# A change to a kernel

A Trainium2 kernel in Tile for eight cores. Each change is traced through the code before it is run; then its result is given, and at the end why.

## The inputs

From the reference program:

~~~python
D_MODEL = 1024
BATCH = 1
SEQ = 4096
DEPTH = 1
HEAD_DIM = 64
ATTN_WIDTH = D_MODEL // 2
N_ATTN_HEADS = ATTN_WIDTH // HEAD_DIM
SG_WIDTH = D_MODEL // 2
SG_GROUP_DIM = 64
N_SG_GROUPS = SG_WIDTH // SG_GROUP_DIM
SG_CHUNK = 128
MEM_WIDTH = D_MODEL // 2
N_MEM_HEADS = 4
MEM_HEAD_DIM = MEM_WIDTH // N_MEM_HEADS
N_MEM = 256
D_MIX = ATTN_WIDTH + SG_WIDTH + MEM_WIDTH
IN_WIDTHS = (ATTN_WIDTH, ATTN_WIDTH, ATTN_WIDTH, ATTN_WIDTH,
             2 * SG_WIDTH, SG_WIDTH,
             MEM_WIDTH, MEM_WIDTH)
IN_WIDTH = sum(IN_WIDTHS)
DILATED_CONFIGS = ((128, 1), (512, 4), (2048, 16))
BAND_BLOCK = 64
N_REL_BUCKETS = 32
REL_MAX_DISTANCE = 1024
EPS = 1e-6
NEG_BIG = -1e30
kernel_name = "hybrid_dilated_sgu_memory_layer"
_first_inputs = setup_float32
_narrow_inputs = setup_float32
~~~

The reference program's inputs, by name, type and shape, before any split over the cores:

~~~text
x: bfloat16 [1, 4096, 1024]
mem: bfloat16 [1, 256, 1024]
norm_g: bfloat16 [1, 1024]
mem_norm_g: bfloat16 [1, 1024]
w_in: bfloat16 [1, 1024, 4608]
sg_ln_g: bfloat16 [1, 512]
sg_ln_b: bfloat16 [1, 512]
sg_w: bfloat16 [1, 8, 128, 128]
sg_b: bfloat16 [1, 8, 128]
w_mem_kv: bfloat16 [1, 1024, 1024]
w_out: bfloat16 [1, 1536, 1024]
rel_bias: bfloat16 [32, 8]
final_norm_g: bfloat16 [1024]
~~~

## The kernel

This version passes the check below.

~~~python
import math
from contextlib import ExitStack
import ml_dtypes
import numpy as np
import concourse.bass as bass
from concourse import mybir
from concourse.libnrt import PhysicalAddress, get_dma_mask_from_physical, logical_to_physical_core_id
F32 = mybir.dt.float32
BF = mybir.dt.bfloat16
ACT = mybir.ActivationFunctionType
ALU = mybir.AluOpType
AX = mybir.AxisListType
BIG = 1.0e30
BRK, LATE = -1.0, -2.0
GROUPS = [list(range(8))]
CFG = ((1, 1, 32), (4, 4, 8), (16, 16, 2))
def input_shard_spec():
    all8 = ("core_a", "core_b", "hbm")
    return {"rel_bias": (None, all8), "w_mem_kv": (None, None, all8)}
def _bucket(rel):
    half, max_exact = 16, 8
    ret = (rel > 0).astype(np.int32) * half
    n = np.abs(rel)
    large = max_exact + (np.log(np.maximum(n, 1).astype(np.float32) / max_exact)
                         / math.log(1024 / max_exact) * (half - max_exact)).astype(np.int32)
    large = np.minimum(large, half - 1)
    return (ret + np.where(n < max_exact, n, large)).astype(np.int32)
def _onehot():
    oh = np.zeros((32, 3 * 129), np.float32)
    rel = np.arange(129) - 64
    for c, (d, _, _) in enumerate(CFG):
        b = _bucket(rel * d)
        oh[b, c * 129 + np.arange(129)] = 1.0
    return oh
def kernel(tc, ins, outs):
    ET = mybir.EngineType
    with tc.manual_schedule(engines={ET.PE, ET.DVE, ET.Activation, ET.SP, ET.Pool}):
        _body(tc, ins, outs)
def send_rows(tc, cc, ogs, ob, sems):
    w = 1024 // len(ogs)
    for arm in tc.SwitchCoreId([mybir.EngineType.Pool], n=512):
        phys, masks, r = _peers(arm)
        dst = PhysicalAddress.from_phys(phys(0))
        for h, og in enumerate(ogs):
            if r == 0:
                continue
            cc.remote_dma(og[:, r, :], ob[:, w * h:w * h + w], remote_sem=sems[h], pid=dst.pnc,
                          routing_id=arm.pa.rid, dma_engine_mask=masks[r])
def wait_rows(tc, cc, ogs, sems):
    for h, og in enumerate(ogs):
        for arm in tc.SwitchCoreId([mybir.EngineType.Pool], n=512):
            phys, masks, r = _peers(arm)
            if r == 0:
                cc.wait_inc(sems[h], sum(bin(m).count("1") for m in masks[1:]), acquire=[og])
def _peers(arm):
    base = arm.logical - arm.logical % 8
    def phys(r):
        return logical_to_physical_core_id(base + r, arm.node_id_4, trn_type="TRN2")
    return phys, [get_dma_mask_from_physical(phys(r), phys(0)) for r in range(8)], arm.logical % 8
def _body(tc, ins, outs):
    nc = tc.nc
    x, mem, w_in = ins["x"], ins["mem"], ins["w_in"]
    out = outs[0]
    with ExitStack() as st:
        E = st.enter_context
        cst = E(tc.tile_pool(name="cst", bufs=1))
        wp = E(tc.tile_pool(name="wp", bufs=5))
        wop = E(tc.tile_pool(name="wop", bufs=3))
        wk = E(tc.tile_pool(name="wk", bufs=2))
        w1 = E(tc.tile_pool(name="w1", bufs=1))
        wk3 = E(tc.tile_pool(name="wk3", bufs=2))
        wk4 = E(tc.tile_pool(name="wk4", bufs=4))
        pj = E(tc.tile_pool(name="pj", bufs=2, space=bass.MemoryType.PSUM))
        ps = E(tc.tile_pool(name="ps", bufs=3, space=bass.MemoryType.PSUM))
        wk8 = E(tc.tile_pool(name="wk8", bufs=7))
        pt = E(tc.tile_pool(name="pt", bufs=2, space=bass.MemoryType.PSUM))
        po = E(tc.tile_pool(name="po", bufs=1, space=bass.MemoryType.PSUM))
        dr = E(tc.tile_pool(name="dr", bufs=1, space=bass.MemoryType.DRAM))
        eye = nc.inline_tensor(np.eye(128, dtype=np.float32).astype(ml_dtypes.bfloat16))
        oh_d = nc.inline_tensor(_onehot().astype(ml_dtypes.bfloat16))
        ident = cst.tile([128, 128], BF, name="ident")
        nc.scalar.dma_start(out=ident[:], in_=eye[:])
        gT = cst.tile([128, 8], BF, name="gT")
        nc.scalar.dma_start(out=gT[:], in_=ins["norm_g"][0].rearrange("(k p) -> p k", p=128))
        gF = cst.tile([128, 8], F32, name="gF")
        nc.vector.tensor_copy(gF[:], gT[:])
        oh = w1.tile([32, 387], BF, name="z")
        nc.scalar.dma_start(out=oh[:], in_=oh_d[:])
        rb = cst.tile([32, 1], BF, name="rb")
        nc.scalar.dma_start(out=rb[:], in_=ins["rel_bias"][:, :])
        mhalf = cst.tile([128, 4], F32, name="mhalf")
        nc.gpsimd.memset(mhalf[:], -0.5)
        pid = nc.sync.partition_id()
        xt = []
        for t in range(4):
            xx = cst.tile([128, 1024], BF, name=f"x{t}")
            nc.sync.dma_start(out=xx[:], in_=x[0, bass.ds(pid * 128 + 1024 * t, 128), :])
            xt.append(xx)
        def wload(c0):
            w = wp.tile([128, 8, 512], BF, name="w")
            nc.sync.dma_start(out=w[:], in_=w_in[0, :, c0:c0 + 512].rearrange("(k p) n -> p k n", p=128))
            return w
        wq = wload(0)
        wk_ = wload(512)
        wv = wload(1024)
        bB1 = wp.tile([128, 4096], BF, name="w")
        sv = bB1[:, 0:2048].rearrange("p (s t e) -> p s t e", s=8, t=4)
        memx = bB1[:, 2048:4096].rearrange("p (m d) -> p m d", m=2)
        sq = wop.tile([64, 8, 512], BF, name="wo")
        sk = wop.tile([64, 8, 512], BF, name="wo")
        bB2 = wop.tile([128, 4096], BF, name="wo")
        hmT = bB2[:, 0:2048].rearrange("p (k m) -> p k m", k=8)
        wm = bB2[:, 2048:3072].rearrange("p (k n) -> p k n", k=8)
        sgw = bB2[:, 3072:4096].rearrange("p (g q) -> p g q", g=8)
        mgT = cst.tile([128, 8], BF, name="mgT")
        nc.sync.dma_start(out=mgT[:], in_=ins["mem_norm_g"][0].rearrange("(k p) -> p k", p=128))
        nc.sync.dma_start(out=memx, in_=mem[0].rearrange("(m p) d -> p m d", p=128))
        nc.sync.dma_start(out=wm, in_=ins["w_mem_kv"][0].rearrange("(k p) n -> p k n", p=128))
        nc.sync.dma_start(out=sgw, in_=ins["sg_w"][0].rearrange("g p q -> p g q"))
        wvv = wload(2560)
        sgb = cst.tile([128, 8], BF, name="sgb")
        nc.sync.dma_start(out=sgb[:], in_=ins["sg_b"][0].rearrange("g p -> p g"))
        lng = cst.tile([128, 512], BF, name="lng")
        lnb = cst.tile([128, 512], BF, name="lnb")
        nc.sync.dma_start(out=lng[:], in_=ins["sg_ln_g"][0:1, :].to_broadcast([128, 512]))
        nc.sync.dma_start(out=lnb[:], in_=ins["sg_ln_b"][0:1, :].to_broadcast([128, 512]))
        def rstd_of(ssq, n, scale, name):
            v = wk.tile([128, n], F32, name=name + "v")
            nc.vector.tensor_scalar(v[:], ssq, scale, 1e-6, ALU.mult, ALU.add)
            r = wk.tile([128, n], F32, name=name + "r")
            nc.gpsimd.tensor_tensor(r[:], v[:], mhalf[:, 0:n], ALU.pow)
            return r
        hT = cst.tile([128, 8, 512], BF, name="hT")
        xr = []
        ssqs = []
        for t in range(4):
            junk = w1.tile([128, 1024], BF, name="junk")
            ssq = wk4.tile([128, 1], F32, name="ssq")
            nc.scalar.activation(junk[:], xt[t][:], ACT.Square, accum_out=ssq[:])
            ssqs.append(ssq)
        def x_rstd(t):
            v = wk4.tile([128, 1], F32, name="xrv")
            nc.vector.tensor_scalar(v[:], ssqs[t][:], 1.0 / 1024, 1e-6, ALU.mult, ALU.add)
            r = wk4.tile([128, 1], F32, name="xrr")
            nc.gpsimd.tensor_tensor(r[:], v[:], mhalf[:, 0:1], ALU.pow)
            xr.append(r)
        tps = {}
        def x_scale(t):
            xs = wk.tile([128, 1024], BF, name="xs")
            nc.vector.tensor_scalar(xs[:], xt[t][:], xr[t][:], None, ALU.mult)
            tp = pt.tile([128, 8, 128], BF, name="pt")
            for k in range(8):
                nc.tensor.transpose(tp[:, k, :], xs[:, 128 * k:128 * k + 128], ident[:])
            tps[t] = tp
        def x_out(t):
            kd = (8, 6, 5, 4)[t]
            nc.vector.tensor_tensor(hT[:, 0:kd, 128 * t:128 * t + 128], tps[t][:, 0:kd, :],
                                    gT[:, 0:kd].unsqueeze(2).to_broadcast([128, kd, 128]), ALU.mult)
            for k in range(kd, 8):
                nc.scalar.mul(hT[:, k, 128 * t:128 * t + 128], tps[t][:, k, :], gF[:, k:k + 1])
        rbB = wk.tile([32, 128], BF, name="at")
        nc.vector.memset(rbB[:], -1.0)
        gy = cst.tile([128, 8, 512], BF, name="gy")
        vt = gy[:].rearrange("p a b -> p (a b)").bitcast(F32)[:, 0:1152].rearrange("p (c t) -> p c t", c=3)
        nc.gpsimd.memset(vt, BIG)
        V1 = cst.tile([128, 33, 1, 65], BF, name="V1")
        V4 = cst.tile([128, 9, 4, 65], BF, name="V4")
        V16 = cst.tile([128, 3, 16, 65], BF, name="V16")
        Vs = (V1, V4, V16)
        vm = cst.tile([128, 2, 4, 129], BF, name="vm")
        pL = [cst.tile([128, 4, 256], BF, name=f"pL{i}") for i in range(2)]
        def pool_init():
            for V in Vs:
                nc.gpsimd.memset(V[:, :, :, 64:65], 2.0)
                nc.gpsimd.memset(V[0:64, 0, :, 0:64], 0.0)
            for V, m in ((V1, 32), (V4, 8), (V16, 2)):
                nc.gpsimd.memset(V[64:128, m, :, :], 0.0)
            nc.gpsimd.memset(vm[:, :, :, 128:129], 2.0)
            for p in pL:
                nc.gpsimd.memset(p[:, :, 0:64], 0.0)
        x_rstd(0)
        x_rstd(1)
        x_scale(0)
        x_rstd(2)
        x_scale(1)
        x_out(0)
        x_rstd(3)
        x_scale(2)
        x_out(1)
        x_scale(3)
        x_out(2)
        x_out(3)
        pool_init()
        nc.vector.tensor_scalar(rbB[:], rbB[:], rb[:], None, ALU.mult)
        acc = ps.tile([128, 512], F32, name="S")
        nc.tensor.matmul(acc[:, 0:387], rbB[:], oh[:], start=True, stop=True)
        nc.vector.tensor_copy(vt[:, :, 0:129], acc[:, 0:387].rearrange("p (c t) -> p c t", c=3))
        vtd = dr.tile([128 * 1152], F32, name="vtd")
        nc.sync.dma_start(out=vtd[:].rearrange("(p f) -> p f", p=128), in_=vt.rearrange("p c t -> p (c t)"))
        Bt = cst.tile([128, 3, 256], F32, name="Bt")
        for c in range(3):
            a = vtd[384 * c:384 * c + 127 * 1151 + 256]
            src = bass.AP(tensor=a.tensor, offset=a.offset, ap=[[1151, 128], [1, 256]])
            nc.sync.dma_start(out=Bt[:, c, :], in_=src)
        QK2 = cst.tile([128, 2, 4, 8, 128], BF, name="QKT")
        nc.gpsimd.memset(QK2[64:128], 0.0)
        QKT = QK2[0:64]
        V_d = dr.tile([4096, 64], BF, name="V_d")
        mssq = wk.tile([128, 2], F32, name="mssq")
        mxs = {}
        def m_scale(m):
            xs = wk.tile([128, 1024], BF, name="xs")
            nc.vector.tensor_scalar(xs[:], memx[:, m, :], mr[:, m:m + 1], None, ALU.mult)
            mxs[m] = xs
        def m_out(m):
            tp = pt.tile([128, 8, 128], BF, name="pt")
            for k in range(8):
                nc.tensor.transpose(tp[:, k, :], mxs[m][:, 128 * k:128 * k + 128], ident[:])
            nc.vector.tensor_tensor(hmT[:, :, 128 * m:128 * m + 128], tp[:],
                                    mgT[:].unsqueeze(2).to_broadcast([128, 8, 128]), ALU.mult)
        sgT = bB1[:, 2048:3072].rearrange("p (g q) -> p g q", g=8)
        for a, w in ((0, wq), (1, wk_)):
            for b in range(4):
                if a == 1 and b == 0:
                    for m in range(2):
                        junk = w1.tile([128, 1024], BF, name="junk")
                        nc.scalar.activation(junk[:], memx[:, m, :], ACT.Square, accum_out=mssq[:, m:m + 1])
                    mr = rstd_of(mssq[:], 2, 1.0 / 1024, "mr")
                if a == 1 and 1 <= b <= 2:
                    m_scale(b - 1)
                if a == 1 and b >= 2:
                    m_out(b - 2)
                acc = pj.tile([128, 512], F32, name="pj")
                for k in range(8):
                    nc.tensor.matmul(acc[:], w[:, k, 128 * b:128 * b + 128], hT[:, k, :], start=(k == 0), stop=(k == 7))
                sc = -0.125 if a == 0 else 1.0
                nc.scalar.mul((sq, sk)[a][:, 2 * b, :], acc[0:64, :], sc)
                nc.vector.tensor_scalar((sq, sk)[a][:, 2 * b + 1, :], acc[64:128, :], sc, None, ALU.mult)
        with tc.collective(replica_groups=GROUPS, shared_outs=[QKT], sems=1) as cc:
            inc = 0
            for a, src in ((0, sq), (1, sk)):
                inc += cc.remote_dma_broadcast_einops(
                    QKT[:, a], src[:].rearrange("e s (t i) -> e s t i", t=4),
                    remote_sem=cc.sems[0], rearrange="R e S t i -> S e t R i")
            cc.wait_inc(cc.sems[0], inc, acquire=[QKT])
        QTf = QK2[:, 0].rearrange("e t r i -> e (t r i)")
        KTf = QK2[:, 1].rearrange("e t r i -> e (t r i)")
        for t in range(4):
            acc = pj.tile([128, 512], F32, name="pj")
            for k in range(8):
                nc.tensor.matmul(acc[:], hT[:, k, 128 * t:128 * t + 128], wv[:, k, :], start=(k == 0), stop=(k == 7))
            if t == 1:
                tp = pt.tile([128, 8, 128], BF, name="pt")
                for g in range(8):
                    nc.tensor.transpose(tp[:, g, :], sgw[:, g, :], ident[:])
                nc.vector.tensor_copy(sgT, tp[:])
            eng = nc.scalar.copy if t % 2 else nc.vector.tensor_copy
            eng(sv[:, :, t, :], acc[:].rearrange("p (s e) -> p s e", s=8))
        with tc.collective(replica_groups=GROUPS, shared_outs=[V_d[:]], sems=1) as cc:
            inc = cc.remote_dma_broadcast_einops(
                V_d[:].rearrange("(t r p) e -> t r p e", t=4, r=8), sv,
                remote_sem=cc.sems[0], rearrange="R p S t e -> S t R p e")
            cc.wait_inc(cc.sems[0], inc, acquire=[V_d[:]])
        warm = wk.tile([128, 4], F32, name="mmt")
        nc.scalar.activation(warm[:], mhalf[:], ACT.Gelu_apprx_tanh)
        acc = pj.tile([128, 512], F32, name="pj")
        for k in range(8):
            nc.tensor.matmul(acc[:, 0:256], wm[:, k, :], hmT[:, k, :], start=(k == 0), stop=(k == 7))
        kvs = wk.tile([128, 256], BF, name="at")
        nc.scalar.copy(kvs[:], acc[:, 0:256])
        kvT = cst.tile([128, 8, 256], BF, name="kvT")
        with tc.collective(replica_groups=GROUPS, shared_outs=[kvT[:]], sems=1) as cc:
            inc = cc.remote_dma_broadcast_einops(kvT[:], kvs[:], remote_sem=cc.sems[0], repeat="R p m -> S p R m")
            cc.wait_inc(cc.sems[0], inc, acquire=[kvT[:]])
        def proj_half(w, t, acc, half):
            for k in range(4 * half, 4 * half + 4):
                nc.tensor.matmul(acc[:], hT[:, k, 128 * t:128 * t + 128], w[:, k, :], start=(k == 0), stop=(k == 7))
        def proj(w, t):
            acc = ps.tile([128, 512], F32, name="S")
            proj_half(w, t, acc, 0)
            proj_half(w, t, acc, 1)
            return acc
        ya = [cst.tile([128, 8, 64], BF, name=f"ya{t}") for t in range(4)]
        ym = [gy[:, t, :] for t in range(4)]
        ys = [cst.tile([128, 512], BF, name=f"ys{t}") for t in range(4)]
        ga = [gy[:, 4 + t, :] for t in range(4)]
        wu = wload(2048)
        def mixing(t, vh, u):
            acc = pj.tile([128, 512], F32, name="pj")
            for g in range(8):
                nc.tensor.matmul(acc[:, 64 * g:64 * g + 64], sgT[:, g, :], vh[:, 64 * g:64 * g + 64], start=True, stop=True)
            mx = wk.tile([128, 8, 64], F32, name="tf")
            nc.vector.tensor_tensor(mx[:], acc[:].rearrange("p (g e) -> p g e", g=8), sgb[:].unsqueeze(2).to_broadcast([128, 8, 64]), ALU.add)
            nc.vector.scalar_tensor_tensor(ys[t][:], mx[:].rearrange("p g e -> p (g e)"), 0.5, u[:], ALU.mult, ALU.mult)
        def vv_unit(t):
            vv = wk.tile([128, 512], BF, name="yg")
            nc.scalar.activation(vv[:], proj(wvv, t)[:], ACT.Gelu_apprx_tanh)
            bs = wk.tile([128, 6], F32, name="bs")
            nc.vector.bn_stats(bs[:], vv[:])
            mv = wk.tile([128, 2], F32, name="mv")
            nc.vector.bn_aggr(mv[:], bs[:])
            r = rstd_of(mv[:, 1:2], 1, 1.0, "lr")
            vh = wk.tile([128, 512], BF, name="mpT")
            nc.vector.tensor_scalar(vh[:], vv[:], mv[:, 0:1], r[:], ALU.subtract, ALU.mult)
            nc.vector.tensor_tensor(vh[:], vh[:], lng[:], ALU.mult)
            nc.vector.tensor_tensor(vh[:], vh[:], lnb[:], ALU.add)
            return vh
        def u_unit(t):
            u = wk.tile([128, 512], BF, name="mp")
            nc.scalar.activation(u[:], proj(wu, t)[:], ACT.Gelu_apprx_tanh)
            return u
        vh0 = vv_unit(0)
        vh1 = vv_unit(1)
        wqm = wload(3584)
        wgm = wload(4096)
        for q, (m, p0) in enumerate(((0, 64), (1, 0), (1, 64), (2, 0))):
            nc.sync.dma_start(out=V16[p0:p0 + 64, m, :, 0:64], in_=V_d[1024 * q:1024 * q + 1024].rearrange("(p r) e -> p r e", r=16))
        v4 = V_d[:].rearrange("(m h p r) e -> h r p m e", m=8, h=2, r=4)
        for r4 in range(4):
            nc.sync.dma_start(out=V4[64:128, 0:8, r4, 0:64], in_=v4[0, r4])
            nc.sync.dma_start(out=V4[0:64, 1:9, r4, 0:64], in_=v4[1, r4])
        v1 = V_d[:].rearrange("(m h p) e -> h p m e", h=2, p=64)
        nc.sync.dma_start(out=V1[64:128, 0:32, 0, 0:64], in_=v1[0])
        nc.sync.dma_start(out=V1[0:64, 1:33, 0, 0:64], in_=v1[1])
        u0 = u_unit(0)
        vh2 = vv_unit(2)
        mixing(0, vh0, u0)
        u1 = u_unit(1)
        mixing(1, vh1, u1)
        vh3 = vv_unit(3)
        u2 = u_unit(2)
        mixing(2, vh2, u2)
        u3 = u_unit(3)
        qmT = cst.tile([128, 4, 512], BF, name="qmT")
        def gate_unit(w, t, dst, mul=False):
            acc = pj.tile([128, 512], F32, name="pj")
            proj_half(w, t, acc, 0)
            yield 1.05
            proj_half(w, t, acc, 1)
            th = wk.tile([128, 512], F32, name="tf")
            nc.scalar.activation(th[:], acc[:], ACT.Tanh, scale=0.5)
            yield 1.05
            if mul:
                gb = wk.tile([128, 512], BF, name="yg")
                nc.vector.scalar_tensor_tensor(gb[:], th[:], 1.0, acc[:], ALU.add, ALU.mult)
                nc.gpsimd.tensor_tensor(dst[:], gb[:], dst[:], ALU.mult)
                gated.add(id(dst))
            else:
                nc.vector.scalar_tensor_tensor(dst[:], th[:], 1.0, acc[:], ALU.add, ALU.mult)
            gated.add(id(dst))
        gated = set()
        def qm_unit(h):
            acc = pj.tile([128, 512], F32, name="pj")
            for k in range(8):
                nc.tensor.matmul(acc[:], wqm[:, k, 128 * h:128 * h + 128], hT[:, k, :], start=(k == 0), stop=(k == 7))
                if k == 3:
                    yield 1.05
            nc.scalar.mul(qmT[:, h, :], acc[:], -(128.0 ** -0.5))
            yield 1.05
        def mem_kv_unit():
            tp = pt.tile([128, 8, 128], BF, name="pt")
            for h in range(4):
                for m in range(2):
                    nc.tensor.transpose(tp[:, 4 * m + h, :], kvT[:, 4 + h, 128 * m:128 * m + 128], ident[:])
            for m in range(2):
                nc.vector.tensor_copy(vm[:, m, :, 0:128], tp[:, 4 * m:4 * m + 4, :])
            yield 0.6
        mem_p, mem_pT = {}, {}
        def mem_S(u):
            t, h2 = u // 2, u % 2
            S = ps.tile([128, 2, 256], F32, name="S")
            for hh in range(2):
                h = 2 * h2 + hh
                nc.tensor.matmul(S[:, hh, :], qmT[:, h, 128 * t:128 * t + 128], kvT[:, h, :], start=True, stop=True)
            mt = wk.tile([128, 4], F32, name="mmt")
            nc.vector.tensor_reduce(mt[:, 0:2], S[:], AX.X, ALU.min)
            p = wk.tile([128, 2, 256], BF, name="mp")
            for hh in range(2):
                nc.scalar.activation(p[:, hh, :], S[:, hh, :], ACT.Exp, bias=mt[:, hh:hh + 1], scale=-1.0)
            mem_p[u] = p
        def mem_T(u):
            p = mem_p.pop(u)
            T = pt.tile([128, 4, 128], BF, name="pt")
            for hh in range(2):
                for m in range(2):
                    nc.tensor.transpose(T[:, 2 * hh + m, :], p[:, hh, 128 * m:128 * m + 128], ident[:])
            pT = wk.tile([128, 4, 128], BF, name="mpT")
            nc.scalar.copy(pT[:], T[:])
            mem_pT[u] = pT
        def mem_O(u):
            t, h2 = u // 2, u % 2
            pT = mem_pT.pop(u)
            o = po.tile([128, 2, 129], F32, name="o")
            for hh in range(2):
                h = 2 * h2 + hh
                for m in range(2):
                    nc.tensor.matmul(o[:, hh, :], pT[:, 2 * hh + m, :], vm[:, m, h, :], start=(m == 0), stop=(m == 1))
            assert id(ym[t]) in gated
            mem_done.add(u)
            rl = wk.tile([128, 2], F32, name="rl")
            nc.vector.reciprocal(rl[:], o[:, :, 128])
            for hh in range(2):
                h = 2 * h2 + hh
                sl = ym[t][:, 128 * h:128 * h + 128]
                nc.vector.scalar_tensor_tensor(sl, o[:, hh, 0:128], rl[:, hh:hh + 1], sl, ALU.mult, ALU.mult)
        wo = []
        def wo_load(k3):
            w = wop.tile([128, 4, 1024], BF, name="wo")
            nc.sync.dma_start(out=w[:], in_=ins["w_out"][0, 512 * k3:512 * k3 + 512, :].rearrange("(k p) n -> p k n", p=128))
            wo.append(w)
        def filler():
            mixing(3, vh3, u3)
            yield 0.3
            wgs = wload(3072)
            wga = wload(1536)
            for k3 in range(3):
                wo_load(k3)
            units = [qm_unit(0), mem_kv_unit(), qm_unit(1), qm_unit(2), qm_unit(3)]
            gs = [gate_unit(wgs, t, ys[t], mul=True) for t in range(4)]
            gm = [gate_unit(wgm, t, ym[t]) for t in range(4)]
            gg = [gate_unit(wga, t, ga[t]) for t in range(4)]
            units += [gm[0], gs[0], gg[0], gm[1], gs[1], gm[2], gm[3], gg[1], gs[2], gg[2], gs[3], gg[3]]
            for unit in units:
                active[0] = True
                yield from unit
                active[0] = False
                yield 0.0
        active = [False]
        mem_done = set()
        def ready(t):
            return (merged.get(t, 99) <= now[0] - 2 and 2 * t + 1 in mem_done
                    and id(ga[t]) in gated and id(ys[t]) in gated)
        def out_full(t):
            while not ready(t):
                yield BRK
            yield from gateB(t)
            yield from trA(t)
            yield from trB(t)
            for n in range(2):
                accs[t] = {n: pj.tile([128, 512], F32, name="pj")[:]}
                for k in range(12):
                    nc.tensor.matmul(accs[t][n], yTs[t][:, k, :], wo[k // 4][:, k % 4, 512 * n:512 * n + 512], start=(k == 0), stop=(k == 11))
                    if k % 4 == 3:
                        if k == 11:
                            z_add(t, n)
                        yield 1.05
        def outs_early():
            yield from out_full(0)
            i = now[0]
            sq = norm(0)
            later(i + 1, lambda: next(sq))
            later(i + 1, lambda: next(sq))
            later(i + 2, lambda: scale(0))
            later(i + 3, lambda: apply(0))
            later(i + 3, send0)
            yield from out_full(1)
        def later(i, f):
            events.setdefault(i, []).append(f)
        mem_at = {}
        w = {}
        yTs, accs, ygs, zs, obs = {}, {}, {}, {}, {}
        def trA(t):
            yield LATE
            yT = wk.tile([128, 12, 128], BF, name="yT")
            yTs[t] = yT
            for b, src in ((1, ys[t]), (2, ym[t])):
                tp = pt.tile([128, 4, 128], BF, name="pt")
                for k in range(4):
                    nc.tensor.transpose(tp[:, k, :], src[:, 128 * k:128 * k + 128], ident[:])
                nc.scalar.copy(yT[:, 4 * b:4 * b + 4, :], tp[:])
                yield 0.3
            yield BRK
        def mmA(t, pool):
            if pool is pj:
                accs[t] = [pj.tile([128, 512], F32, name="pj")[:] for _ in range(2)]
            else:
                accs[t] = [ps.tile([128, 2, 256], F32, name="S")[:].rearrange("p a b -> p (a b)") for _ in range(2)]
            for n in range(2):
                for k in range(4, 12):
                    nc.tensor.matmul(accs[t][n], yTs[t][:, k, :], wo[k // 4][:, k % 4, 512 * n:512 * n + 512], start=(k == 4), stop=False)
                    if k == 7:
                        yield 1.05
                yield 1.05
        def gateB(t):
            yg = wk.tile([128, 512], BF, name="yg")
            nc.vector.tensor_tensor(yg[:], ya[t][:].rearrange("p r e -> p (r e)"), ga[t][:], ALU.mult)
            ygs[t] = yg
            yield BRK
        def trB(t):
            yield LATE
            tp = pt.tile([128, 4, 128], BF, name="pt")
            for k in range(4):
                nc.tensor.transpose(tp[:, k, :], ygs[t][:, 128 * k:128 * k + 128], ident[:])
            nc.scalar.copy(yTs[t][:, 0:4, :], tp[:])
            yield 0.3
            yield BRK
        def mmB(t):
            yT, acc = yTs[t], accs[t]
            for n in range(2):
                sl = slice(512 * n, 512 * n + 512)
                for k in range(4):
                    nc.tensor.matmul(acc[n], yT[:, k, :], wo[0][:, k, sl], start=False, stop=(k == 3))
                yield 1.05
                z_add(t, n)
        def z_add(t, n):
            if n == 0:
                if t % 2:
                    z = hT[:, 0:4, :].rearrange("p a b -> p (a b)").bitcast(F32)
                else:
                    z = w1.tile([128, 1024], F32, name="z")[:]
                zs[t] = (z, wk4.tile([128, 2], F32, name="ssq2"))
            sl = slice(512 * n, 512 * n + 512)
            nc.vector.tensor_tensor(zs[t][0][:, sl], accs[t][n], xt[t][:, sl], ALU.add)
        def norm(t):
            z, ssq = zs[t]
            junk = w1.tile([128, 1024], BF, name="junk")
            for n in range(2):
                sl = slice(512 * n, 512 * n + 512)
                nc.scalar.activation(junk[:, sl], z[:, sl], ACT.Square, scale=1.0 / 32, accum_out=ssq[:, n:n + 1])
                yield BRK
        def scale(t):
            z, ssq = zs[t]
            v = wk.tile([128, 1], F32, name="frv")
            nc.vector.scalar_tensor_tensor(v[:], ssq[:, 0:1], 1e-6, ssq[:, 1:2], ALU.add, ALU.add)
            r = wk.tile([128, 1], F32, name="frr")
            nc.gpsimd.tensor_tensor(r[:], v[:], mhalf[:, 0:1], ALU.pow)
            obs[t] = (wk.tile([128, 1024], BF, name="xs"), r)
        def apply(t):
            ob, r = obs[t]
            z, ssq = zs[t]
            w = 256 if t == 3 else 512
            for n in range(1024 // w):
                sl = slice(w * n, w * n + w)
                nc.vector.scalar_tensor_tensor(ob[:, sl], z[:, sl], r[:], fg[:, sl], ALU.mult, ALU.mult)
        def store(t, ogs):
            w = 1024 // len(ogs)
            with tc.If(pid == 0):
                for n, og in enumerate(ogs):
                    nc.sync.dma_start(out=out[0, 1024 * t + 128:1024 * t + 1024, w * n:w * n + w].rearrange("(r p) c -> p r c", p=128), in_=og[:, 1:8, :])
                nc.sync.dma_start(out=out[0, 1024 * t:1024 * t + 128, :], in_=obs[t][0][:])
        def og_pair():
            return [wp.tile([128, 8, 512], BF, name="w")[:] for _ in range(2)]
        def send0():
            ogs = og_pair()
            with tc.collective(replica_groups=GROUPS, shared_outs=ogs, sems=2, alternate_barrier_sems=True) as cc:
                cc.wait_entry_barrier(synchronizes=ogs)
                send_rows(tc, cc, ogs, obs[0][0], cc.sems)
                wait_rows(tc, cc, ogs, cc.sems)
            events.setdefault(now[0] + 2, []).append(lambda: store(0, ogs))
        OD = dr.tile([2, 4096, 34], F32, name="OD")
        Ls = {}
        nl = [0]
        def att_S(c, tiles):
            d, R, NM = CFG[c]
            kind = [(64 if n == 0 else 0, 192 if n == NM - 1 else 256) for r, n in tiles]
            if c == 0:
                t, j0 = tiles[0][1] // 8, tiles[0][1] % 8
                if j0 == 0:
                    Ls[t] = wk.tile([128, 3, 8, 34], F32, name="L")
                os_ = Ls[t][:, 0, j0:j0 + 4, :]
            else:
                os_ = wk8.tile([128, 4, 34], F32, name="os")[:]
            mt = os_[:, :, 33]
            if all(k[0] for k in kind) or all(k[1] == 192 for k in kind):
                p = pL[nl[0] % 2]
                nl[0] += 1
            else:
                p = wk3.tile([128, 4, 256], BF, name="p")
                if kind[0][0]:
                    nc.gpsimd.memset(p[:, 0, 0:64], 0.0)
                if kind[3][1] == 192:
                    nc.gpsimd.memset(p[:, 3, 192:256], 0.0)
            Ss = []
            for h in range(2):
                S = ps.tile([128, 2, 256], F32, name="S")
                Ss.append(S)
                for ii in range(2):
                    r, n = tiles[2 * h + ii]
                    lo, hi = kind[2 * h + ii]
                    q0 = r + d * 128 * n
                    k0 = r + d * (128 * n - 64 + lo)
                    nk = hi - lo
                    nc.tensor.matmul(S[:, ii, lo:hi], QTf[:, q0:q0 + 127 * d + 1:d], KTf[:, k0:k0 + (nk - 1) * d + 1:d], start=True, stop=True)
            for h in range(2):
                s2 = wk4.tile([128, 2, 256], F32, name="s2")
                for ii in range(2):
                    i = 2 * h + ii
                    lo, hi = kind[i]
                    nc.vector.tensor_tensor_reduce(s2[:, ii, lo:hi], Ss[h][:, ii, lo:hi], Bt[:, c, lo:hi], 1.0, 3.0e38, ALU.add, ALU.min, mt[:, i:i + 1])
                    nc.scalar.activation(p[:, i, lo:hi], s2[:, ii, lo:hi], ACT.Exp, bias=mt[:, i:i + 1], scale=-1.0)
            return c, tiles, kind, os_, p
        def att_T(stt):
            c, tiles, kind, os_, p = stt
            T = pt.tile([128, 4, 2, 128], BF, name="pt")
            pT = wk3.tile([128, 4, 2, 128], BF, name="pT")
            for i in range(4):
                lo, hi = kind[i]
                nc.tensor.transpose(T[:, i, 0, :], p[:, i, 0:128], ident[:])
                nc.tensor.transpose(T[:, i, 1, :], p[:, i, 128:256], ident[:])
            nc.vector.tensor_copy(pT[:], T[:])
            return c, tiles, kind, os_, pT
        def att_O(stt):
            c, tiles, kind, os_, pT = stt
            d, R, NM = CFG[c]
            V = Vs[c]
            o = po.tile([128, 4, 65], F32, name="o")
            for i, (r, n) in enumerate(tiles):
                nc.tensor.matmul(o[:, i, :], pT[:, i, 0, :], V[:, n, r, :], start=True, stop=False)
                nc.tensor.matmul(o[:, i, :], pT[:, i, 1, :], V[:, n + 1, r, :], start=False, stop=True)
            nc.scalar.copy(os_[:, :, 0:32].bitcast(BF), o[:, :, 0:64])
            nc.scalar.copy(os_[:, :, 32:33], o[:, :, 64:65])
            if d > 1:
                r0, n0 = tiles[0]
                base = d * 128 * n0
                dst = OD[c - 1, base:base + 128 * d, :].rearrange("(p r) e -> p r e", r=d)[:, r0:r0 + 4, :]
                nc.sync.dma_start(out=dst, in_=os_)
        def merge_load(t):
            for c in (2, 1):
                nc.sync.dma_start(out=Ls[t][:, c], in_=OD[c - 1, 1024 * t:1024 * t + 1024].rearrange("(j p) e -> p j e", p=128))
        def merge(t):
            L = Ls.pop(t)
            lv, tv = L[:, :, :, 32], L[:, :, :, 33]
            ve = nc.vector if t == 3 else nc.gpsimd
            M = wk.tile([128, 8], F32, name="M")
            nc.vector.tensor_reduce(M[:], tv.rearrange("p c j -> p j c"), AX.X, ALU.min)
            f = wk.tile([128, 3, 8], F32, name="f")
            ve.tensor_tensor(f[:], M[:].unsqueeze(1).to_broadcast([128, 3, 8]), tv, ALU.subtract)
            nc.scalar.activation(f[:], f[:], ACT.Exp)
            yield
            fl = wk.tile([128, 3, 8], F32, name="fl")
            ve.tensor_tensor(fl[:], f[:], lv, ALU.mult)
            ls = wk.tile([128, 8], F32, name="ls")
            ve.tensor_tensor(ls[:], fl[:, 0], fl[:, 1], ALU.add)
            ve.tensor_tensor(ls[:], ls[:], fl[:, 2], ALU.add)
            yield
            nc.vector.reciprocal(ls[:], ls[:])
            ve.tensor_tensor(f[:], f[:], ls[:].unsqueeze(1).to_broadcast([128, 3, 8]), ALU.mult)
            fo = w1.tile([128, 3, 8, 64], BF, name="fo")
            at = wk.tile([128, 8, 64], BF, name="at")
            ve.tensor_tensor(fo[:], L[:, :, :, 0:32].bitcast(BF), f[:].unsqueeze(3).to_broadcast([128, 3, 8, 64]), ALU.mult)
            ve.tensor_tensor(fo[:, 0], fo[:, 0], fo[:, 1], ALU.add)
            ve.tensor_tensor(at[:], fo[:, 0], fo[:, 2], ALU.add)
            with tc.collective(replica_groups=GROUPS, shared_outs=[ya[t][:]], sems=1) as cc:
                inc = cc.remote_dma_broadcast_einops(ya[t][:], at[:], remote_sem=cc.sems[0], rearrange="R p S e -> S p R e")
                cc.wait_inc(cc.sems[0], inc, acquire=[ya[t][:]])
        sched = []
        for t in range(4):
            if t % 2 == 0:
                sched += [(2, [(4 * g + i, t // 2) for i in range(4)], None) for g in range(4)]
            sched += [(1, [(i, 2 * t + g) for i in range(4)], (t, g - 2)) for g in range(2)]
            sched += [(0, [(0, 8 * t + 4 * g + i) for i in range(4)], (t, g)) for g in range(2)]
        fg = cst.tile([128, 1024], BF, name="fg")
        nc.sync.dma_start(out=fg[:], in_=ins["final_norm_g"][:].unsqueeze(0).to_broadcast([128, 1024]))
        merged = {}
        now = [0]
        fill = filler()
        credit = [0.0]
        first = outs_early()
        def run_fill(budget, early=False):
            credit[0] += budget
            while active[0] and (credit[0] > 0 or not early):
                c = next(fill, None)
                credit[0] -= c or 0.0
            blocked = active[0]
            floor = 0.0 if early else -1.1
            while credit[0] > (0.0 if blocked else floor):
                if not blocked:
                    c = next(first, None)
                    blocked = c is None or c == BRK or (c == LATE and early)
                    if not blocked and c != LATE:
                        credit[0] -= c
                    continue
                c = next(fill, None)
                if c is None:
                    credit[0] = min(credit[0], 0.0)
                    break
                credit[0] -= c
        def run_tail(budget):
            credit[0] = budget
            while credit[0] > 0:
                c = next(fill, None)
                if c is None:
                    c = next(first, None)
                if c is None:
                    break
                credit[0] -= max(c, 0.0)
        def drain():
            while next(fill, None) is not None:
                pass
            for c in first:
                pass
        def right_edges():
            for p in pL:
                nc.gpsimd.memset(p[:, :, 192:256], 0.0)
        events = {8: [right_edges]}
        pend_T = pend_O = None
        n = len(sched)
        PER = 1.8
        def after_O(i, mg):
            if mg is None:
                return
            t, g = mg
            if g == -1:
                merge_load(t)
            elif g == 1 and t < 3:
                def mm():
                    m = merge(t)
                    next(m)
                    yield
                    next(m)
                    yield
                    for _ in m:
                        pass
                    merged[t] = now[0]
                m = mm()
                for k in range(1, 4):
                    events.setdefault(i + k, []).append(lambda: next(m, None))
        for i in range(n):
            now[0] = i
            c, tiles, mg = sched[i]
            cur = att_S(c, tiles) + (mg,)
            for ev in events.pop(i, ()):
                ev()
            run_fill(PER / 2, early=True)
            nxt = None
            if i - 3 in mem_at:
                mem_O(mem_at[i - 3])
            u = len(mem_at)
            if u < 8 and id(ym[u // 2]) in gated and i - 1 not in mem_at:
                mem_at[i] = u
                mem_S(mem_at[i])
            if pend_T is not None:
                nxt = att_T(pend_T[:5]) + (pend_T[5],)
            if i - 1 in mem_at:
                mem_T(mem_at[i - 1])
            run_fill(PER / 2)
            if pend_O is not None:
                att_O(pend_O[:5])
                after_O(i, pend_O[5])
            pend_O, pend_T = nxt, cur
        def flush(i):
            for k in sorted(events):
                if k <= i:
                    for ev in events.pop(k):
                        ev()
        def run(*gens):
            for g in gens:
                for _ in g:
                    pass
        def late_mem(i):
            if i - 3 in mem_at:
                mem_O(mem_at[i - 3])
            if i - 1 in mem_at:
                mem_T(mem_at[i - 1])
        assert len(mem_at) == 8
        now[0] = n
        flush(n)
        run_tail(1.0)
        late_mem(n)
        last = att_T(pend_T[:5])
        run_tail(1.0)
        att_O(pend_O[:5])
        after_O(n, pend_O[5])
        run_tail(1.6)
        late_mem(n + 1)
        att_O(last)
        m3 = merge(3)
        next(m3)
        now[0] = n + 4
        run_tail(2.0)
        late_mem(n + 2)
        flush(n + 4)
        drain()
        run(trA(2), norm(1))
        next(m3)
        scale(1)
        run(gateB(2), m3)
        apply(1)
        og1, og2 = og_pair(), og_pair()
        og3 = wp.tile([128, 2, 8, 256], BF, name="w")
        og3 = [og3[:, 0], og3[:, 1], kvT[:], qmT[:].rearrange("p h n -> p (h n)").rearrange("p (r c) -> p r c", r=8)]
        full = og1 + og2 + og3
        with tc.collective(replica_groups=GROUPS, shared_outs=full, sems=8, alternate_barrier_sems=True) as cc:
            cc.wait_entry_barrier(synchronizes=full)
            sems = cc.sems
            run(mmA(2, ps))
            send_rows(tc, cc, og1, obs[1][0], sems[0:2])
            run(trB(2), mmB(2), trA(3), norm(2))
            scale(2)
            wait_rows(tc, cc, og1, sems[0:2])
            store(1, og1)
            apply(2)
            run(gateB(3))
            send_rows(tc, cc, og2, obs[2][0], sems[2:4])
            run(mmA(3, pj), trB(3), mmB(3), norm(3))
            wait_rows(tc, cc, og2, sems[2:4])
            store(2, og2)
            scale(3)
            apply(3)
            send_rows(tc, cc, og3, obs[3][0], sems[4:8])
            wait_rows(tc, cc, og3, sems[4:8])
        store(3, og3)
~~~

## The check

Each version is built for the chip and then run in the instruction-level simulator with its race detector on. The run must end, and the outputs must be finite and agree with the reference within bounds. A version can fail by a data race, a semaphore race, a deadlock, NaN or inf, wrong values, a read of memory that it has not written, or a refusal by the build. The simulator fills memory that was never written with NaN and refuses most reads of bytes that still belong to an earlier tile. Tile gives a tile its slot at its first write; tiles of one tag take their slots in the order in which the code first writes them, while other ready work may be reordered; a deadlock over slots is found when the kernel is built.

## Change 1, to the kernel above

~~~diff
--- before.py
+++ after.py
@@ -431,10 +431,12 @@
             return (merged.get(t, 99) <= now[0] - 2 and 2 * t + 1 in mem_done
                     and id(ga[t]) in gated and id(ys[t]) in gated)
         def out_full(t):
+            while not (2 * t + 1 in mem_done and id(ys[t]) in gated):
+                yield BRK
+            yield from trA(t)
             while not ready(t):
                 yield BRK
             yield from gateB(t)
-            yield from trA(t)
             yield from trB(t)
             for n in range(2):
                 accs[t] = {n: pj.tile([128, 512], F32, name="pj")[:]}
@@ -450,9 +452,10 @@
             sq = norm(0)
             later(i + 1, lambda: next(sq))
             later(i + 1, lambda: next(sq))
-            later(i + 2, lambda: scale(0))
-            later(i + 3, lambda: apply(0))
-            later(i + 3, send0)
+            later(i + 1.9, lambda: scale(0))
+            later(i + 2, lambda: apply(0, 0))
+            later(i + 2.5, lambda: apply(0, 1))
+            later(i + 2.5, send0)
             yield from out_full(1)
         def later(i, f):
             events.setdefault(i, []).append(f)
@@ -504,7 +507,7 @@
                 z_add(t, n)
         def z_add(t, n):
             if n == 0:
-                if t % 2:
+                if t == 3:
                     z = hT[:, 0:4, :].rearrange("p a b -> p (a b)").bitcast(F32)
                 else:
                     z = w1.tile([128, 1024], F32, name="z")[:]
@@ -525,11 +528,11 @@
             r = wk.tile([128, 1], F32, name="frr")
             nc.gpsimd.tensor_tensor(r[:], v[:], mhalf[:, 0:1], ALU.pow)
             obs[t] = (wk.tile([128, 1024], BF, name="xs"), r)
-        def apply(t):
+        def apply(t, half=None):
             ob, r = obs[t]
             z, ssq = zs[t]
             w = 256 if t == 3 else 512
-            for n in range(1024 // w):
+            for n in range(1024 // w) if half is None else (half,):
                 sl = slice(w * n, w * n + w)
                 nc.vector.scalar_tensor_tensor(ob[:, sl], z[:, sl], r[:], fg[:, sl], ALU.mult, ALU.mult)
         def store(t, ogs):
@@ -715,13 +718,18 @@
                 m = mm()
                 for k in range(1, 4):
                     events.setdefault(i + k, []).append(lambda: next(m, None))
+        def flush(i):
+            for k in sorted(events):
+                if k <= i:
+                    for ev in events.pop(k):
+                        ev()
         for i in range(n):
             now[0] = i
             c, tiles, mg = sched[i]
             cur = att_S(c, tiles) + (mg,)
-            for ev in events.pop(i, ()):
-                ev()
+            flush(i)
             run_fill(PER / 2, early=True)
+            flush(i + 0.5)
             nxt = None
             if i - 3 in mem_at:
                 mem_O(mem_at[i - 3])
@@ -737,12 +745,8 @@
             if pend_O is not None:
                 att_O(pend_O[:5])
                 after_O(i, pend_O[5])
+            flush(i + 0.9)
             pend_O, pend_T = nxt, cur
-        def flush(i):
-            for k in sorted(events):
-                if k <= i:
-                    for ev in events.pop(k):
-                        ev()
         def run(*gens):
             for g in gens:
                 for _ in g:
~~~

### Trace

1. Hunks in order.
 - `out_full`: `trA(t)` moves ahead of the `ready` loop behind its own guard. Touches tags "yT" (wk, 2 slots) and "pt" (PSUM, 2 slots), and reads `ys[t]`, `ym[t]`.
 - `outs_early`: scale at i+1.9, apply halves at i+2 and i+2.5, `send0` at i+2.5. Touches "xs", "frv", "frr", the "w" slots and the send0 semaphores.
 - `z_add`: only t=3 uses `hT`. t=1 now takes tag "z" of pool `w1`, which has one slot.
 - `apply`: optional half.
 - `flush` is defined before the loop and called at i, i+0.5 and i+0.9 in each trip.

2. Scheduling mode: `manual_schedule` lists PE, DVE, Activation, SP and Pool, so the order per engine is taken as code order. A wait on an instruction that stands earlier in the code can then be met. The danger is a wait on one that stands later.

3. Early `trA`: are `ys[t]` and `ym[t]` final? The guard is `2 * t + 1 in mem_done and id(ys[t]) in gated`. The gate unit with `mul=True` does `gated.add` after its Pool multiply into `ys[t]`. `mem_O(u)` does `mem_done.add(u)` and then, in the same call, issues the DVE multiplies into `ym[t]`. Units go in increasing u, so 2t precedes 2t+1. No later line writes either buffer, so both are settled before the transposes.

4. Slots for the early `trA`: "yT" tiles come as t=0, 1, 2, 3. `trA(2)` needs the slot of t=0, whose last reads are the matmuls of `out_full(0)`. `trA(2)` is called after `drain()`. Each `tp` is written and copied out by ScalarE inside one resume of the generator, so no "pt" slot is held across another user. `trB` fills `yTs[t][:, 0:4]` before k=0..3 is read.

5. Tag "z", one slot: `oh`, then z0, z1, z2. `oh` is last read by the bias matmul. z1 is first written by `z_add(1, 0)`, and z0 is last read by `apply(0, 1)`. Both are on DVE. If the code emitted `z_add(1,0)` first, DVE would wait for its own later instruction, a deadlock over the slot. So the question is which comes first.

6. When is i set? The schedule has entries 0-7 for t=0, 8-11 for t=1, 12-19 for t=2 and 20-23 for t=3; n=24. Entry 7 has its `att_O` at trip 9, and its merge steps at 10, 11, 12, so `merged[0]=12` and `ready(0)` is possible from 14. Entry 11 gives `merged[1]=16` and `ready(1)` from 18. The filler costs 0.3+2.1+0.6+6.3 before gm0 and 11.4 after it, at 1.8 per trip. So mem unit 0 starts near trip 6 or 7, unit 1 finishes near 11 or 12, and gg0 (15.6) is done near 8. `trA(0)` then runs near 12. From 14: gateB ends in BRK, trB costs 0.3 and ends in BRK, and six steps of 1.05 take about 3.5 trips. `out_full(0)` ends near trip 17 to 19.

7. From that end, in half trips E (early) and L (late). `run_fill` leaves credit at or below 0: a blocked loop runs until credit is not positive, and an exhausted filler sets `min(credit, 0.0)`. So E starts with at most 0.9.
 - Entry in L_i: LATE passes, 0.3, 0.3, BRK. E_{i+1}: gateB, BRK. L_{i+1}: trB, 0.3, BRK. E_{i+2}: one step of 1.05 takes 0.9 to -0.15, and the loop stops.
 - Entry in E_i: LATE blocks. L_i does trA and BRK. From E_{i+1} it is the same.
 
 `z_add(1,0)` stands after the third group of matmuls and needs two more resumes, so L_{i+2} at the earliest. `flush(i + 0.5)` stands between E and L, so `apply(0,1)` due at i+2.5 is emitted first. Debt, or a `ready(1)` that is not yet true, only delays `z_add`. The order holds, by exactly half a trip.

8. Could this fall into the tail, where `run_tail` ignores BRK and key 24.5 is not reached by `flush(n)`? That needs i of 22 or more. Step 6 gives about 17 to 19, and 21 would still be flushed inside the loop at 23.5. `send0` then sets the store at `now[0] + 2` = i+4, at most 25, covered by `flush(n + 4)`. No event is lost.

9. z1 to z2: `apply(1)` is in the tail before `run(mmA(2, ps))`, and `z_add(2,0)` comes with `mmB(2)` later. z3 goes to `hT` after `drain()`, when no projection still has to read it. Taking t=1 out of `hT` removes an overwrite while filler units could remain.

10. Order of the normalisation of t=0: both `next(sq)` at i+1 write both `ssq` columns. Scale at i+1.9 is emitted by `flush` at the end of trip i+1; were a rounding to miss it, the next `flush(i+2)` would take 1.9 before 2 because of `sorted`. `apply(0,0)` writes columns 0-511 and `apply(0,1)` 512-1023. Under key i+2.5 the list order puts `apply(0,1)` before `send0`, so both halves of `ob` are written before they are sent.

11. `send0` slots: "w" has five. Before it come ten tiles, ending in wgm, wgs, wga. Its two take the places of wu and wqm, last read by `u_unit(3)` and `qm_unit(3)` long before. The final `og` tiles come after `drain()`. "xs": obs[2] is first written after store(0) is emitted.

12. Collectives: all cores emit the same order. `send0` at about 19.5 to 21.5 stays between the merge of t=1 (trip 16) and that of t=2 (trip 24). `send_rows` and `wait_rows` are unchanged, so semaphore counts are too. Pool's wait on core 0 needs only sends emitted earlier in the other cores' programs.

13. `flush` iterates over a sorted copy and pops, so an event that adds key i+4 is safe. The integer events (merge, `right_edges` at 8) still run right after `att_S`. `for n in range(...) if half is None else (half,)` parses as intended.

14. Weighing: the riskiest new access is z1 in the single "z" slot. It is closed by `flush(i + 0.5)` standing before the late `run_fill`, together with the three BRK yields. No fault was found; a pass is expected, with the residual risk in the tight timing of step 7.

Verdict before the run: it passes the check (chance of passing: 87 in 100).

### Result

The version passed the check.

## Why change 1 passed

A near version produced NaN or inf:

~~~text
concourse.bass_interp.WorkerFailure: Worker process crashed during simulation: 2 (exit code 1), 4 (exit code 1), 5 (exit code 1), 6 (exit code 1), 7 (exit code 1), 8 (exit code 1)
Worker 2 raised bass_rust.NonfiniteError: the PE array's copy of I-3250's weights has 32 nan elements, 0.1953125%
(The other workers' errors are in this exception's `raised`, and on stderr.)
~~~

From that version to this one:

~~~diff
--- before.py
+++ after.py
@@ -508,5 +508,5 @@
         def z_add(t, n):
             if n == 0:
-                if t % 2:
+                if t == 3:
                     z = hT[:, 0:4, :].rearrange("p a b -> p (a b)").bitcast(F32)
                 else:
~~~

Moving `trA(t)` ahead of the `ready` loop lets `out_full(1)` reach `z_add(1, 0)` earlier, while `run_fill` serves `first` before `fill`. Gate units such as `gs[3]` and `gg[3]` can then still be waiting to be emitted. Their `proj_half` loads `hT[:, k, 128 * t:128 * t + 128]` as matmul weights.

The near version kept `if t % 2:`, so z of t=1 was written as fp32 over `hT[:, 0:4, :]`. Its message reports 32 NaN elements in the PE's weights. That is 32 of 16384, or 1 in 512: what random low halves of fp32 words give when read as bf16, since half the elements are low halves and about 1 in 256 of those has an all-ones exponent. The one differing line and this rate point to `hT`; the message names no buffer, so the matmul is likely a late gate projection.

The rule comes from the code: a read emitted after an overwrite gets the new bytes. No line makes z wait for the remaining projections. With `if t == 3:`, z1 takes the `w1` tag "z", and `z_add(3, ...)` comes after `drain()`.

The passing kernel has the old line too. It was likely protected by emission order alone: its later `out_full(1)`, and `run_tail` and `drain`, which take `fill` before `first`.

The single "z" slot is safe because `apply(0, 1)` is flushed before z1's first write.

On a chip. No chip run of this version is shown, and a pass in the simulator leaves that open.

The trace in hindsight. The forecast was right. Steps 5, 7 and 9 decided it: 7 puts `apply(0,1)` before `z_add(1,0)`, and 9 sees the overwrite of `hT` that the near version's run bears out, though in one unquantified sentence. By the trace's own costs the filler needs 9.3 + 25.2 = 34.5, and `first` spends 7.2 on t=0, so units do remain near trip 19.

One step is false. Step 12: "Pool's wait on core 0 needs only sends emitted earlier". A default `cc.wait_inc` executes nothing and holds no engine; later accesses of `og` wait for the count.

Step 6's trips 17 to 19 are an estimate. The pass settles that no slot deadlock arose, not the exact trip.

To carry over. When a change makes one generator run earlier among interleaved work, check every buffer it reuses as scratch against reads that the other generator has yet to emit, here the gate projections' weights in `hT`.
